# A change to a kernel

A Trainium2 kernel in Tile. Each change is traced through the code before it is run; then its result is given, and at the end why.

## The inputs

From the reference program:

~~~python
D_MODEL = 1024
BATCH = 1
SEQ = 512
DEPTH = 2
GROUP_WIDTH = D_MODEL // 4
MIX_WIDTH = 4 * GROUP_WIDTH
FOX_HEADS = 4
FOX_HEAD_DIM = GROUP_WIDTH // FOX_HEADS
Q_BLOCK = 128
GLA_HEADS = 4
GLA_DV = GROUP_WIDTH // GLA_HEADS
GLA_DK = GLA_DV // 2
GLA_GATE_RANK = 16
GLA_GATE_TAU = 16.0
GLA_CHUNK = 64
MLA_HEADS = 4
MLA_NOPE_DIM = 64
MLA_ROPE_DIM = 32
MLA_V_DIM = GROUP_WIDTH // MLA_HEADS
MLA_Q_LORA = 256
MLA_KV_LORA = 128
ROPE_THETA = 10000.0
SSM_D_INNER = GROUP_WIDTH
SSM_HEAD_DIM = 64
SSM_HEADS = SSM_D_INNER // SSM_HEAD_DIM
SSM_GROUPS = 2
SSM_STATE = 128
SSM_CONV = 4
SSM_CHUNK = 128
SSM_CONV_DIM = SSM_D_INNER + 2 * SSM_GROUPS * SSM_STATE
FFN_HIDDEN = -(-8 * D_MODEL // (3 * 256)) * 256
EPS = 1e-6
IN_COLS = sum(IN_SPLITS)
kernel_name = "hybrid_fox_gla_mla_ssd_block"
~~~

The reference program's inputs, by name, type and shape:

~~~text
x: float32 [1, 512, 1024]
positions: int32 [1, 512]
norm1: float32 [2, 1024]
w_in: float32 [2, 1024, 3000]
fox_f_bias: float32 [2, 4]
gla_gate_w2: float32 [2, 16, 128]
gla_gate_b: float32 [2, 128]
gla_out_norm: float32 [2, 64]
mla_q_norm: float32 [2, 256]
mla_w_uq: float32 [2, 256, 384]
mla_kv_norm: float32 [2, 128]
mla_w_ukv: float32 [2, 128, 512]
ssm_conv_w: float32 [2, 4, 768]
ssm_conv_b: float32 [2, 768]
ssm_dt_bias: float32 [2, 4]
ssm_A_log: float32 [2, 4]
ssm_D: float32 [2, 4]
ssm_norm: float32 [2, 256]
w_out: float32 [2, 1024, 1024]
norm2: float32 [2, 1024]
w_gate: float32 [2, 1024, 2816]
w_up: float32 [2, 1024, 2816]
w_down: float32 [2, 2816, 1024]
final_norm: float32 [1024]
~~~

## The kernel

This version passes the check below. Parts that the changes do not touch are left out, as marked.

~~~python
import numpy as np
import concourse.bass as bass
import concourse.tile as tile
from concourse import mybir
AF = mybir.ActivationFunctionType
ALU = mybir.AluOpType
F32 = mybir.dt.float32
F32R = mybir.dt.float32r
I32 = mybir.dt.int32
PSUM = bass.MemoryType.PSUM
P = 128
T = 512
NB = T // P
D = 1024
KC = D // P
HID = 2816
HC = HID // P
EPS = 1e-6
FQ, FK, FV, FF = 0, 256, 512, 768
GQ, GK, GV, GR, GG = 772, 900, 1028, 1284, 1540
MCQ, MCKV, MKR = 1556, 1812, 1940
SZ, SXBC, SDT = 1972, 2228, 2996
NEG = -1.0e30
TAU = 16.0
AHEAD = 2
LOOKAHEAD = 2
RATE_F, RATE_M = 2, 2
FRONT_COLS = (GR, GR + 128, SZ, SZ + 128) + tuple(SXBC + 128 * j for j in range(6))
RINGS = dict(a=8, b=8, l=8, m=4, gv=2, fv=2, gg=1, gq=1, as_=3, at=2, g=5, f=6)
ACT_SET = "natural_log_exp_and_others"
HID_PARTS = ((0, 8), (8, 15), (15, 22))
def on_pool(i):
    return False
def _rope_inv():
    return np.float32(10000.0) ** (-(np.arange(16, dtype=np.float32) / np.float32(16.0)))
def _consts():
    c = np.zeros((P, 2), np.float32)
    d = np.arange(P) % 32
    c[:, 0] = _rope_inv()[d % 16]
    c[:, 1] = np.where(d < 16, -1.0, 1.0)
    return c
def _pieces():
    full = 6.283185307179586476925286766559
    rest, out = full, []
    for bits in (8, 8, 8, 24):
        m, e = np.frexp(rest)
        q = np.floor(m * 2.0 ** bits) / 2.0 ** bits * 2.0 ** e
        out.append(float(np.float32(q)))
        rest = rest - out[-1]
    return out
def trunk(tc, I, out, depth=2, dbg=None):
    nc = tc.nc
    PE, V, S, G = nc.tensor, nc.vector, nc.scalar, nc.gpsimd
    def blk(i, n=P):
        return slice(i * n, (i + 1) * n)
    from contextlib import ExitStack
    with ExitStack() as es:
        pool = lambda name, bufs=1, **k: es.enter_context(tc.tile_pool(name=name, bufs=bufs, **k))
        cp = pool("const")
        xp = pool("resid")
        ap = pool("act", bufs=8)
        wp = pool("weights", bufs=3)
        sp = pool("small", bufs=1)
        mp = pool("mix", bufs=1)
        pj = pool("psum_proj", bufs=2, space=PSUM)
        pm = pool("psum_mix", bufs=4, space=PSUM)
        pa = pool("psum_acc", bufs=2, space=PSUM)
        def ps_proj(name):
            return pj.tile([P, T], F32, tag="pj", name=name)
        def ps_mix(name):
            return pm.tile([P, T], F32, tag="pm", name=name)
        def ps_acc(name):
            return pa.tile([P, T], F32, tag="pa", name=name)
        def tmp(tag, name, cols=T, dt=F32, parts=P):
            return mp.tile([parts, cols], dt, tag=tag, bufs=RINGS[tag], name=name)
        ones = cp.tile([P, P], F32, name="ones")
        V.memset(ones, 1.0)
        onec = ones[:, 0:1]
        ident = cp.tile([P, P], F32, name="ident")
        G.affine_select(ident, ones, pattern=[[-1, P]], compare_op=ALU.is_equal, fill=0.0, base=0,
                        channel_multiplier=1)
        tri = cp.tile([P, P], F32, name="tri")
        G.affine_select(tri, ones, pattern=[[1, P]], compare_op=ALU.is_ge, fill=0.0, base=0,
                        channel_multiplier=-1)
        zeros = tmp("f", "zeros", P)
        V.memset(zeros, 0.0)
        maskT = cp.tile([P, P], F32, name="maskT")
        G.affine_select(maskT, zeros, pattern=[[1, P]], compare_op=ALU.is_ge, fill=NEG, base=0,
                        channel_multiplier=-1)
        maskA = cp.tile([P, T], F32, name="maskA")
# ... lines 91 to 93 left out
        ones_h = cp.tile([P, P], F32, name="ones_h")
# ... lines 95 to 97 left out
        gmask = cp.tile([P, 64], I32, name="gmask")
        for half in range(2):
            V.tensor_copy(gmask[blk(half, 64)], tri[blk(half, 64), blk(half, 64)])
        restart = cp.tile([P, 8, 64], F32, name="restart")
        V.memset(restart, 1.0)
        V.memset(restart[:, :, 0:1], 0.0)
        sel = cp.tile([40, 4, P], F32R, name="sel")
        for h in range(4):
            V.tensor_tensor(sel[:, h, :], ident[0:40, 4 + h:5 + h].broadcast_to((40, P)),
                            ident[0:40, 36 + h:37 + h].broadcast_to((40, P)), op=ALU.add)
        S.preload_act_table_set(ACT_SET)
        xb = []
        for b in range(NB):
            xb.append([])
            for half in range(2):
                t = tmp("a", f"x_{b}_{half}")
                nc.sync.dma_start(t, I["x"][0, blk(b), blk(half, T)])
                xb[b].append(t)
        prow = tmp("f", "prow", P)
        V.memset(prow, 0.0)
        for src, r0, n in (("norm1", 0, 16), ("norm2", 16, 16)):
            nc.scalar.dma_start(prow[r0:r0 + n, :], I[src].rearrange("l (k p) -> (l k) p", p=P))
        nc.scalar.dma_start(prow[32:80, :], I["ssm_conv_w"].rearrange("l t (k p) -> (l t k) p", p=P))
        nc.scalar.dma_start(prow[80:92, :], I["ssm_conv_b"].rearrange("l (k p) -> (l k) p", p=P))
# ... lines 122 to 125 left out
        nc.scalar.dma_start(prow[104:112, :], I["final_norm"].rearrange("(k p) -> k p", p=P))
        for half in range(2):
            nc.scalar.dma_start(prow[112:114, blk(half, 64)], I["gla_out_norm"])
        bc = cp.tile([P, 2, 16], F32, name="bc")
        for i, nm in enumerate(("fox_f_bias", "ssm_dt_bias", "ssm_A_log", "ssm_D")):
            nc.gpsimd.dma_start(bc[:, :, 4 * i:4 * i + 4], I[nm].unsqueeze(0).broadcast_to((P, 2, 4)))
        posi = tmp("g", "posi", T, I32)
        nc.gpsimd.dma_start(posi, I["positions"].broadcast_to((P, T)))
        rc = cp.tile([P, 2], F32, name="rc")
        nc.gpsimd.dma_start(rc, I["rope_const"])
        pps = ps_mix("pps")
        PE.transpose(pps[:, 0:P], prow, ident)
        pc = cp.tile([P, P], F32, name="pc")
        V.tensor_copy(pc, pps[:, 0:P])
        col = lambda i: pc[:, i:i + 1]
        dcol = cp.tile([P, 2, 2], F32, name="dcol")
        for c in range(2):
# ... lines 143 to 145 left out
        gsgn = cp.tile([P, 8], F32, name="gsgn")
        V.memset(gsgn[:, 0:4], -1.0)
        V.memset(gsgn[:, 4:8], 1.0)
        gbias = cp.tile([P, 2, 8], F32, name="gbias")
        gfac = cp.tile([P, 2, 8], F32, name="gfac")
        V.tensor_tensor(gbias, bc[:, :, 0:8], gsgn.unsqueeze(1).broadcast_to((P, 2, 8)), op=ALU.mult)
        V.memset(gfac, -1.0)
        S.activation(gfac[:, :, 4:8], bc[:, :, 8:12], AF.Exp)
        V.tensor_scalar(gfac[:, :, 4:8], gfac[:, :, 4:8], -1.0, None, op0=ALU.mult)
        cs = cp.tile([P, T], F32, name="cs")
        def rope_tables():
            ang, kk, ab = tmp("g", "ang"), tmp("g", "kk"), tmp("g", "ab")
            V.tensor_copy(ang, posi)
            V.tensor_scalar(ang, ang, rc[:, 0:1], None, op0=ALU.mult)
            V.tensor_scalar(kk, ang, float(1.0 / (2.0 * np.pi)), 12582912.0, op0=ALU.mult, op1=ALU.add)
            V.tensor_scalar(kk, kk, -12582912.0, None, op0=ALU.add)
            for c in _pieces():
                V.scalar_tensor_tensor(ang, kk, -c, ang, op0=ALU.mult, op1=ALU.add)
            pi = float(np.nextafter(np.float32(np.pi), np.float32(0)))
            V.tensor_scalar(ang, ang, pi, -pi, op0=ALU.min, op1=ALU.max)
            V.scalar_tensor_tensor(ab, ang, -1.0, ang, op0=ALU.mult, op1=ALU.max)
            V.tensor_scalar(ab, ab, -1.0, float(np.pi / 2), op0=ALU.mult, op1=ALU.add)
            S.activation(cs[64:96], ab[64:96], AF.Sin)
            S.activation(cs[96:128], ang[96:128], AF.Sin)
            V.tensor_scalar(cs[96:128], cs[96:128], rc[96:128, 1:2], None, op0=ALU.mult)
            V.memset(cs[0:64], 1.0)
        class Weights:
            def __init__(self):
                self.queue, self.ready, self.n = [], [], 0
            def add(self, load, nk, ncol, pack=None):
                self.queue.append((load, nk, ncol, pack))
            def fetch(self):
                load, nk, ncol, pack = self.queue.pop(0)
                i, n = self.n, nk * ncol
                self.n += 1
                raw = wp.tile([P, 1024], F32, tag="wr", name=f"wr{i}")
                load(raw[:, :n].rearrange("p (k c) -> p k c", k=nk), raw)
                h = wp.tile([P, 1024], F32R, tag="wh", name=f"wh{i}")
                lo = wp.tile([P, 1024], F32R, tag="wl", name=f"wl{i}")
                if pack is None:
                    S.copy(h[:, :n], raw[:, :n])
                    E = G if on_pool(i) else V
                    E.tensor_tensor(lo[:, :n], raw[:, :n], h.bitcast(F32)[:, :n], op=ALU.subtract)
                else:
                    for dst, src in pack:
                        S.copy(dst(h), src(raw))
                        V.tensor_tensor(dst(lo), src(raw), dst(h.bitcast(F32)), op=ALU.subtract)
                    nk, ncol = pack_shape[nk, ncol]
                    n = nk * ncol
                self.ready.append(tuple(t[:, :n].rearrange("p (k c) -> p k c", k=nk) for t in (h, lo)))
            def get(self):
                while self.queue and len(self.ready) < AHEAD + 1:
                    self.fetch()
                return self.ready.pop(0)
        W = Weights()
        pack_shape = {(2, 384): (2, 512), (1, 512): (1, 512)}
        def add_block(*srcs):
            nk = sum(s.shape[0] for s in srcs) // P
            def load(v, raw):
                k = 0
                for s in srcs:
                    n = s.shape[0] // P
                    nc.sync.dma_start(v[:, k:k + n, :], s.rearrange("(k p) c -> p k c", p=P))
                    k += n
            W.add(load, nk, srcs[0].shape[1])
        def add_small(l):
            def load(v, raw):
                G.memset(raw, 0.0)
                w = I["w_in"][l].rearrange("(k p) c -> p k c", p=P)
                for dst, src, n in ((0, FF, 4), (4, SDT, 4), (32, GG, 16), (64, MKR, 32), (96, MKR + 16, 16),
                                    (112, MKR, 16)):
                    nc.sync.dma_start(v[:, :, dst:dst + n], w[:, :, src:src + n])
            W.add(load, KC, P)
        def add_mla(l):
            v8 = lambda t, n: t[:, :8 * n].rearrange("p (k c) -> p k c", k=8)
            cut = lambda a, n, w: (lambda t: v8(t, w)[:, :, a:a + n])
            W.add(lambda v, raw: nc.sync.dma_start(v, I["mla_w_uq"][l].rearrange("(k p) c -> p k c", p=P)), 2, 384,
                  [(cut(d0, n, 128), cut(s0, n, 96)) for d0, s0, n in ((0, 0, 96), (96, 80, 16), (112, 64, 16))])
            dst = lambda i: (lambda t: t[:, blk(i, 256)].rearrange("p (h c) -> p h c", h=4))
            src = lambda i: (lambda t: t[:, :512].rearrange("p (h c) -> p h c", h=4)[:, :, blk(i, 64)])
            W.add(lambda v, raw: nc.sync.dma_start(raw[:, :512], I["mla_w_ukv"][l]), 1, 512,
                  [(dst(i), src(i)) for i in range(2)])
        def layer_weights(l):
            win, wout = I["w_in"][l], I["w_out"][l]
            cols = lambda c0: add_block(win[:, c0:c0 + P])
            add_small(l)
            for c0 in FRONT_COLS + (GQ, GK):
                cols(c0)
            tok = lambda c0: (add_block(win[0:512, c0:c0 + 256]), add_block(win[512:1024, c0:c0 + 256]))
            tok(GV)
            for c0 in (MCKV, MCQ, MCQ + P, FK, FQ):
                cols(c0)
            tok(FV)
            cols(FK + P)
            cols(FQ + P)
            add_mla(l)
            for i in range(4):
                add_block(wout[768:1024, blk(i, 256)], wout[256:512, blk(i, 256)])
            for r0 in (0, 512):
                for i in range(2):
                    add_block(wout[r0:r0 + 256, blk(i, 512)])
            for j0, j1 in HID_PARTS:
                for j in range(j0, j1):
                    add_block(I["w_gate"][l][:, blk(j)])
                    add_block(I["w_up"][l][:, blk(j)])
                for m in range(KC):
                    add_block(I["w_down"][l, j0 * P:j1 * P, blk(m)])
        for l in range(depth):
            layer_weights(l)
        def prod(ps, w, act, c0=0):
            wh, wl = w
            n = len(act)
            for k, (ah, al) in enumerate(act):
                PE.matmul(ps, lhsT=wh[:, k, c0:c0 + P], rhs=ah, start=k == 0, stop=False)
                PE.matmul(ps, lhsT=wl[:, k, c0:c0 + P], rhs=ah, start=False, stop=False)
                PE.matmul(ps, lhsT=wh[:, k, c0:c0 + P], rhs=al, start=False, stop=k == n - 1)
        def prod_tok(ps, parts, b):
            n = len(parts)
            for k, ((ah, al), wh, wl) in enumerate(parts):
                PE.matmul(ps, lhsT=ah[:, blk(b)], rhs=wh, start=k == 0, stop=False)
                PE.matmul(ps, lhsT=ah[:, blk(b)], rhs=wl, start=False, stop=False)
                PE.matmul(ps, lhsT=al[:, blk(b)], rhs=wh, start=False, stop=k == n - 1)
        def rsqrt(ps, n, tag, name, r=None):
            v, t = tmp(tag, f"{name}v"), tmp(tag, f"{name}t")
            r = tmp(tag, f"{name}r") if r is None else r
            V.tensor_scalar(v, ps, 1.0 / n, EPS, op0=ALU.mult, op1=ALU.add)
            S.activation(t, v, AF.Ln)
            S.activation(r, t, AF.Exp, scale=-0.5)
            S.activation(t, r, AF.Square)
            V.scalar_tensor_tensor(v, t, -0.5, v, op0=ALU.mult, op1=ALU.mult)
            V.scalar_tensor_tensor(r, v, 1.5, r, op0=ALU.add, op1=ALU.mult)
            return r
        class Norm:
            def __init__(self, g0, name, final=False):
                self.g0, self.name, self.final, self.act = g0, name, final, []
            def chunk(self, k):
                name, g = self.name, col(self.g0 + k)
                ah = ap.tile([P, T], F32 if self.final else F32R, tag="ah", name=f"{name}h{k}")
                S.activation(ah, xT[k], AF.Copy, scale=g)
                if not self.final:
                    al = ap.tile([P, T], F32R, tag="al", name=f"{name}l{k}")
                    V.scalar_tensor_tensor(al, xT[k], g, ah.bitcast(F32), op0=ALU.mult, op1=ALU.subtract)
                    ah = (ah, al)
                self.act.append(ah)
                if k == 0:
                    self.acc = sp.tile([P, T], F32, tag="nacc", name=f"{name}acc")
                    S.activation(self.acc, xT[k], AF.Square)
                else:
                    sq = tmp("f", f"{name}q{k}")
                    S.activation(sq, xT[k], AF.Square)
                    G.tensor_tensor(self.acc, self.acc, sq, op=ALU.add)
            def finish(self):
                ps = ps_mix(f"{self.name}ms")
                PE.matmul(ps, lhsT=ones, rhs=self.acc, start=True, stop=True)
                r = sp.tile([P, T], F32, tag="rn", name=f"{self.name}r")
                return self.act, rsqrt(ps, D, "f", self.name, r)
        def token_column(r, name):
            pr = ps_mix(f"{name}p")
            for b in range(NB):
                PE.matmul(pr[:, b:b + 1], lhsT=r[0:1, blk(b)], rhs=onec[0:1], start=True, stop=True)
            c = sp.tile([P, 4], F32, tag="rcol", name=name)
            V.tensor_copy(c, pr[:, 0:4])
            return c
        def mix_tile(name):
            return tmp("m", f"{name}mix")
        def mix_operand(src, name):
            h = ap.tile([P, T], F32R, tag="ah", name=f"{name}mh")
            lo = ap.tile([P, T], F32R, tag="al", name=f"{name}ml")
            S.copy(h, src)
            V.tensor_tensor(lo, src, h.bitcast(F32), op=ALU.subtract)
            return h, lo
        def joint_gates(l, sm, res):
            ps = ps_mix(f"jg{l}")
            for b in range(NB):
                PE.transpose(ps[:, 8 * b:8 * b + 8], sm[0:8, blk(b)], ident[0:8, 0:8])
            j = lambda nm: sp.tile([P, 4, 8], F32, tag=f"j{nm}", name=f"j{nm}{l}")
            f2 = lambda t: t.rearrange("p b c -> p (b c)")
            bcast = lambda t: t.unsqueeze(1).broadcast_to((P, 4, 8))
            y, e, s, s2, p, spl, a, csum, tot = (j(n) for n in ("y", "e", "s", "q", "p", "sp", "a", "cs", "tot"))
            V.tensor_tensor(y, ps[:, 0:32].rearrange("p (b c) -> p b c", b=4), bcast(gsgn), op=ALU.mult)
            V.tensor_tensor(y, y, bcast(gbias[:, l, :]), op=ALU.add)
            V.scalar_tensor_tensor(e, y, -1.0, y, op0=ALU.mult, op1=ALU.max)
            S.activation(e, e, AF.Exp, scale=-1.0)
            V.tensor_scalar(s, e, 2.0, None, op0=ALU.add)
            V.reciprocal(s, s)
            V.tensor_tensor(s, e, s, op=ALU.mult)
            V.tensor_tensor(s2, s, s, op=ALU.mult)
            V.tensor_scalar(p, s2, 2.0 / 17, None, op0=ALU.mult)
            for k in range(7, 0, -1):
                V.scalar_tensor_tensor(p, p, 2.0 / (2 * k + 1), s2, op0=ALU.add, op1=ALU.mult)
            V.scalar_tensor_tensor(p, p, 2.0, s, op0=ALU.add, op1=ALU.mult)
            V.scalar_tensor_tensor(spl, y, 0.0, p, op0=ALU.max, op1=ALU.add)
            V.tensor_tensor(a, spl, bcast(gfac[:, l, :]), op=ALU.mult)
            yield
            pc_ = ps_mix(f"jc{l}")
            PE.matmul(pc_[:, 0:32], lhsT=tri, rhs=f2(a), start=True, stop=True)
            PE.matmul(pc_[:, 32:64], lhsT=ones, rhs=f2(a), start=True, stop=True)
            V.tensor_copy(f2(csum), pc_[:, 0:32])
            V.tensor_copy(f2(tot), pc_[:, 32:64])
            pre = sp.tile([P, 3, 4], F32, tag="jpre", name=f"jpre{l}")
            V.tensor_copy(pre[:, 0, :], tot[:, 0, 0:4])
            for b in (1, 2):
                V.tensor_tensor(pre[:, b, :], pre[:, b - 1, :], tot[:, b, 0:4], op=ALU.add)
            V.tensor_tensor(csum[:, 1:4, 0:4], csum[:, 1:4, 0:4], pre, op=ALU.add)
            yield
            pr = ps_mix(f"jr{l}")
            for b in range(NB):
                PE.transpose(pr[0:8, blk(b)], csum[:, b, :], ident)
            rows = sm[0:8]
            S.copy(rows, pr[0:8, :])
            rr = sp.tile([40, T], F32R, tag="jrr", name=f"jrr{l}")
            V.memset(rr.bitcast(F32), 0.0)
            V.tensor_copy(rr[0:8], rows)
            V.tensor_tensor(rr[32:40], rows, rr.bitcast(F32)[0:8], op=ALU.subtract)
            ncs = sp.tile([P, 4, 4], F32, tag="jn", name=f"jn{l}")
            V.tensor_scalar(ncs, csum[:, :, 4:8], -1.0, None, op0=ALU.mult)
            dec = sp.tile([P, 4, 4], F32, tag="jd", name=f"jd{l}")
            V.tensor_tensor(dec, ncs, tot[:, :, 4:8], op=ALU.add)
            res.update(rows=rows, rr=rr, spl=spl, ncs=ncs, dec=dec, tot=tot)
        def ssm(l, fr, g_, res):
# ... lines 366 to 369 left out
            etot = sp.tile([P, 4, 4], F32, tag="jet", name=f"jet{l}")
# ... lines 371 to 443 left out
        def gla_gate(l, sm, res):
            w2 = sp.tile([48, P], F32, tag="w2", name=f"w2{l}")
            nc.gpsimd.dma_start(w2[32:48], I["gla_gate_w2"][l])
            pg = ps_mix(f"gg{l}")
            PE.matmul(pg, lhsT=w2[32:48], rhs=sm[32:48, :], start=True, stop=True)
            b2 = col(92 + l)
            mn, e = tmp("g", f"gmn{l}"), tmp("g", f"ge{l}")
            V.tensor_scalar(mn, pg, b2, 0.0, op0=ALU.add, op1=ALU.min)
            S.activation(e, pg, AF.Abs, bias=b2)
            S.activation(e, e, AF.Exp, scale=-1.0)
            S.activation(e, e, AF.Ln, bias=onec)
            G.tensor_tensor(mn, mn, e, op=ALU.subtract)
            yield
            Gc = tmp("gg", f"gG{l}")
            V.tensor_tensor_scan(Gc, restart.rearrange("p c t -> p (c t)"), mn, 0.0, op0=ALU.mult, op1=ALU.add)
            res.append(Gc)
        def gla(l, q, k, v, rg, Gc, res):
# ... lines 461 to 469 left out
            eg = sp.tile([P, 8], F32, tag="geg", name=f"geg{l}")
# ... lines 471 to 487 left out
            def roles(h):
                qs, ks = (tmp("b", f"{nm}{l}_{h}", parts=96) for nm in ("gqs", "gks"))
                a = 32 * h
                first = lambda t, a: c8(t[a:a + 32])[:, :, 0:32]
                second = lambda t, a: c8(t[a:a + 32])[:, :, 32:64]
                for t, src, ed, half in ((qs, q, eqd, second), (ks, k, ekd, first)):
                    G.memset(t, 0.0)
                    V.tensor_tensor(half(t, 0), half(src, a), half(e32, a), op=ALU.mult)
                    V.tensor_tensor(first(t, 32), first(src, a), first(ed, a), op=ALU.mult)
                    V.tensor_tensor(second(t, 64), second(src, a), second(ed, a), op=ALU.mult)
                return qs, ks
            st = [None]
            for c in range(7):
# ... lines 501 to 505 left out
                s = mp.tile([P, 64], F32, tag=f"gst{c}", name=f"gst{l}_{c}")
# ... lines 507 to 548 left out
        def attention(l, nm, kd, qh, kh, v, res):
            def front(h, qb):
                n, u = (qb + 1) * P, f"{nm}{l}_{h}_{qb}"
                ps = ps_mix(f"s{u}")
                PE.matmul(ps[:, :n], lhsT=qh[h][:kd, blk(qb)], rhs=kh[h][:kd, :n], start=True, stop=True)
                s = tmp("as_", f"as{u}")
                mx = sp.tile([P, 2], F32, tag="amx", bufs=8, name=f"mx{u}")
                V.tensor_tensor_reduce(s[:, :n], ps[:, :n], maskA[:, T - n:], 1.0, 3.0e38, ALU.add, ALU.min,
                                       accum_out=mx[:, 0:1])
                S.activation(s[:, :n], s[:, :n], AF.Exp, scale=-1.0, bias=mx[:, 0:1], accum_out=mx[:, 1:2])
                V.reciprocal(mx[:, 1:2], mx[:, 1:2])
                V.tensor_scalar(s[:, :n], s[:, :n], mx[:, 1:2], None, op0=ALU.mult)
                return s
            def back(h, qb, s, o):
                n, u = (qb + 1) * P, f"{nm}{l}_{h}_{qb}"
                pt = ps_mix(f"pt{u}")
                for kb in range(qb + 1):
                    PE.transpose(pt[:, blk(kb)], s[:, blk(kb)], ident)
                t = tmp("at", f"at{u}")
                S.copy(t[:, :n], pt[:, :n])
                for kb in range(qb + 1):
                    PE.matmul(o[blk(h % 2, 64), blk(qb)], lhsT=v[kb // 2][:, blk(4 * (kb % 2) + h, 64)],
                              rhs=t[:, blk(kb)], start=False, stop=kb == qb, skip_group_check=True)
            blocks = [(h, qb) for h in range(4) for qb in range(NB)]
            o, held = None, []
            for i in range(len(blocks) + LOOKAHEAD):
                if i < len(blocks):
                    held.append(front(*blocks[i]))
                if i >= LOOKAHEAD:
                    h, qb = blocks[i - LOOKAHEAD]
                    if (h % 2, qb) == (0, 0):
                        o = ps_acc(f"{nm}o{l}_{h // 2}")
                        V.memset(o, 0.0)
                    back(h, qb, held.pop(0), o)
                    if (h % 2, qb) == (1, NB - 1):
                        res.append(mix_operand(o, f"{nm}{l}_{h // 2}"))
                yield
        def latents(l, cq, ckv, res):
            for nm, chunks, g0 in (("k", [ckv], 98 + l), ("q", cq, 94 + 2 * l)):
# ... lines 588 to 592 left out
                if len(sqs) == 2:
                    G.tensor_tensor(sqs[0], sqs[0], sqs[1], op=ALU.add)
                ps = ps_mix(f"mn{nm}{l}")
                PE.matmul(ps, lhsT=ones, rhs=sqs[0], start=True, stop=True)
                rn = rsqrt(ps, P * len(chunks), "f", f"mr{nm}{l}")
                parts = []
                for i, c in enumerate(chunks):
                    V.scalar_tensor_tensor(c, c, col(g0 + i), rn, op0=ALU.mult, op1=ALU.mult)
                    h = tmp("l", f"m{nm}h{l}_{i}", dt=F32R)
                    lo = tmp("l", f"m{nm}l{l}_{i}", dt=F32R)
                    S.copy(h, c)
                    V.tensor_tensor(lo, c, h.bitcast(F32), op=ALU.subtract)
                    parts.append((h, lo))
                res[nm] = parts
                yield
        class Runner:
            def __init__(self):
                self.act = []
            def start(self, gen, rate=1):
                self.act.append((gen, rate))
            def step(self):
                for item in list(self.act):
                    for _ in range(item[1]):
                        if next(item[0], self) is self:
                            self.act.remove(item)
                            break
            def drain(self, *gens):
                while any(g in [a[0] for a in self.act] for g in gens):
                    self.step()
        R = Runner()
        xT = [xp.tile([P, T], F32, name=f"xT{k}") for k in range(KC)]
        norm = Norm(0, "n1_0")
        for k in range(KC):
            ps = ps_proj(f"xt_{k}")
            for b in range(NB):
                PE.transpose(ps[:, blk(b)], xb[b][k // 4][:, blk(k % 4)], ident)
            if k % 2:
                S.copy(xT[k], ps)
            else:
                V.tensor_copy(xT[k], ps)
            norm.chunk(k)
        for l in range(depth):
            act, r = norm.finish()
            ps = ps_proj(f"sm{l}")
            prod(ps, W.get(), act)
            sm = sp.tile([P, T], F32, tag="sm", name=f"sm{l}")
            V.tensor_tensor(sm, ps, r, op=ALU.mult)
            gates = {}
            R.start(joint_gates(l, sm, gates))
            R.step()
            rcol = token_column(r, f"rcol{l}")
            rg, fr = [], []
            for j in range(10):
                ps = ps_proj(f"ft{l}_{j}")
                prod(ps, W.get(), act)
                a = tmp("f", f"fa{l}_{j}")
                if j < 4:
                    V.tensor_tensor(a, ps, r, op=ALU.mult)
                else:
                    c = tmp("f", f"cv{l}_{j}")
                    V.tensor_tensor(c, ps, r, op=ALU.mult)
                    wc = lambda t: col(32 + l * 24 + t * 6 + j - 4)
                    S.activation(a, c, AF.Identity, scale=wc(3), bias=col(80 + l * 6 + j - 4))
                    for n in (1, 2, 3):
                        V.scalar_tensor_tensor(a[:, n:], c[:, :T - n], wc(3 - n), a[:, n:], op0=ALU.mult, op1=ALU.add)
                o = tmp("b" if j < 2 else "a", f"fo{l}_{j}")
                silu = S.activation(o, a, AF.Silu)
                (rg if j < 2 else fr).append(o)
                if l == 0 and j == 1:
                    rope_tables()
                R.step()
            with tc.issue_after(silu.ins):
                S.preload_act_table_set(ACT_SET)
            mix_a = {"s": [], "g": []}
            Gl = []
            R.start(gla_gate(l, sm, Gl))
            R.start(ssm(l, fr, gates, mix_a["s"]), 2)
            R.step()
            def plain(tag, name, scale=1.0):
                ps = ps_proj(f"{name}{l}")
                prod(ps, W.get(), act)
                t = tmp(tag, f"{name}t{l}")
                V.scalar_tensor_tensor(t, ps, scale, r, op0=ALU.mult, op1=ALU.mult)
                R.step()
                return t
            def tokens(tag):
                v = [tmp(tag, f"{tag}{l}_{i}") for i in range(2)]
                ws = [W.get(), W.get()]
                parts = [(act[k], ws[k // 4][0][:, k % 4, :], ws[k // 4][1][:, k % 4, :]) for k in range(KC)]
                for b in range(NB):
                    ps = ps_proj(f"{tag}p{l}_{b}")[:, 0:256]
                    prod_tok(ps, parts, b)
                    S.activation(v[b // 2][:, blk(b % 2, 256)], ps, AF.Copy, scale=rcol[:, b:b + 1])
                    if b % 2:
                        R.step()
                return v
            gq = plain("b", "gq", 32.0 ** -0.5)
            gk = plain("b", "gk")
            gv = tokens("gv")
            R.start(gla(l, gq, gk, gv, rg, Gl[0], mix_a["g"]), 2)
            ckv = plain("f", "mckv")
            cq = [plain("f", f"mcq{c}") for c in range(2)]
# ... lines 695 to 719 left out
            for hd in range(4):
# ... lines 721 to 723 left out
                V.scalar_tensor_tensor(t, ps, -(96.0 ** -0.5), cs, op0=ALU.mult, op1=ALU.mult)
                mqh.append(t)
                if hd % 2:
                    R.step()
            wk = W.get()
            mkh = [tmp("b", f"mkh{l}_{hd}") for hd in range(4)]
            for c in range(2):
                ps = ps_proj(f"uk{l}_{c}")
                prod(ps, wk, lat["k"], c0=c * P)
                S.copy(mkh[2 * c][0:64], ps[0:64])
                last = V.tensor_copy(mkh[2 * c + 1][0:64], ps[64:128])
            R.step()
            x, x2 = tmp("f", f"mrx{l}"), tmp("f", f"mrx2{l}")
            V.tensor_tensor(x[64:128], sm[64:128], cs[64:128], op=ALU.mult)
            S.copy(x2[64:96], x[96:128])
            with tc.issue_after(last.ins):
                V.tensor_tensor(mkh[0][64:96], x[64:96], x2[64:96], op=ALU.add)
            V.tensor_copy(mkh[0][96:128], mkh[0][64:96])
            for hd in range(1, 4):
                V.tensor_copy(mkh[hd][64:128], mkh[0][64:128])
            mv = [tmp("l", f"mv{l}_{i}") for i in range(2)]
            for b in range(NB):
                ps = ps_proj(f"uv{l}_{b}")[:, 0:256]
                prod_tok(ps, [(lat["k"][0], wk[0][:, 0, 256:512], wk[1][:, 0, 256:512])], b)
                S.copy(mv[b // 2][:, blk(b % 2, 256)], ps)
            R.step()
            g_m = attention(l, "m", P, mqh, mkh, mv, mix_m)
            R.start(g_m, RATE_M)
            norm = Norm(16 + l * 8, f"n2_{l}")
            ops = [mix_operand(t, f"mo{l}_{i}") for i, t in enumerate(mix_a["s"] + mix_a["g"])]
            for i in range(4):
                w = W.get()
                for c in range(2):
                    m = 2 * i + c
                    ps = ps_proj(f"oa{l}_{m}")
                    prod(ps, w, ops, c0=c * P)
                    V.tensor_tensor(xT[m], xT[m], ps, op=ALU.add)
                    R.step()
            for nm, ops in (("f", mix_f), ("m", mix_m)):
                if nm == "m":
                    R.drain(g_m)
                for i in range(2):
                    w = W.get()
                    for c in range(4):
                        m = 4 * i + c
                        ps = ps_proj(f"o{nm}{l}_{m}")
                        prod(ps, w, ops, c0=c * P)
                        V.tensor_tensor(xT[m], xT[m], ps, op=ALU.add)
                        R.step()
                        if nm == "m":
                            norm.chunk(m)
            act, r = norm.finish()
            last_layer = l == depth - 1
            norm = Norm(104, "nf", final=True) if last_layer else Norm((l + 1) * 8, f"n1_{l + 1}")
            for j0, j1 in HID_PARTS:
                us = []
                for j in range(j0, j1):
                    pg = ps_proj(f"g{l}_{j}")
                    prod(pg, W.get(), act)
                    t, s = tmp("f", f"ft{l}_{j}"), tmp("f", f"fs{l}_{j}")
                    V.tensor_tensor(t, pg, r, op=ALU.mult)
                    silu = S.activation(s, t, AF.Silu)
                    G.tensor_tensor(s, s, r, op=ALU.mult)
                    pu = ps_proj(f"u{l}_{j}")
                    prod(pu, W.get(), act)
                    V.tensor_tensor(t, pu, s, op=ALU.mult)
                    uh = tmp("a", f"uh{l}_{j}", dt=F32R)
                    ul = tmp("b", f"ul{l}_{j}", dt=F32R)
                    S.copy(uh, t)
                    V.tensor_tensor(ul, t, uh.bitcast(F32), op=ALU.subtract)
                    us.append((uh, ul))
                if j1 == HC:
                    with tc.issue_after(silu.ins):
                        S.preload_act_table_set(ACT_SET)
                for m in range(KC):
                    ps = ps_proj(f"d{l}_{j0}_{m}")
                    prod(ps, W.get(), us)
                    V.tensor_tensor(xT[m], xT[m], ps, op=ALU.add)
                    if j1 == HC:
                        norm.chunk(m)
        xg, r = norm.finish()
        rcol = token_column(r, "frcol")
        for b in range(NB):
            for half in range(2):
                ps = ps_proj(f"fo{b}_{half}")
                for k in range(4):
                    PE.transpose(ps[:, blk(k)], xg[4 * half + k][:, blk(b)], ident)
                o = tmp("g", f"foo{b}_{half}")
                if half:
                    V.tensor_scalar(o, ps, rcol[:, b:b + 1], None, op0=ALU.mult)
                else:
                    S.activation(o, ps, AF.Copy, scale=rcol[:, b:b + 1])
                nc.sync.dma_start(out[0, blk(b), half * 512:half * 512 + 512], o)
_INS = ["x", "positions", "norm1", "w_in", "fox_f_bias", "gla_gate_w2", "gla_gate_b", "gla_out_norm",
        "mla_q_norm", "mla_w_uq", "mla_kv_norm", "mla_w_ukv", "ssm_conv_w", "ssm_conv_b", "ssm_dt_bias",
        "ssm_A_log", "ssm_D", "ssm_norm", "w_out", "norm2", "w_gate", "w_up", "w_down", "final_norm"]
def kernel(**inputs):
    import concourse.bacc as bacc
    from concourse.bass_utils import run_bass_kernel_spmd
    nc = bacc.Bacc("TRN2", target_bir_lowering=False, num_devices=1)
    arrays = {f"in_{n}_dram": np.ascontiguousarray(inputs[n]) for n in _INS}
    arrays["in_rope_const_dram"] = _consts()
    I = {}
    for n in _INS + ["rope_const"]:
        a = arrays[f"in_{n}_dram"]
        I[n] = nc.dram_tensor(f"in_{n}_dram", a.shape, mybir.dt.from_np(a.dtype), kind="ExternalInput").ap()
    out = nc.dram_tensor("out_0_dram", (1, T, D), F32, kind="ExternalOutput").ap()
    with tile.TileContext(nc) as tc:
        trunk(tc, I, out)
    r = run_bass_kernel_spmd(nc, [arrays], core_ids=[0])
    return r.results[0]["out_0_dram"]
~~~

## The check

Each version is built for the chip and then run in the instruction-level simulator with its race detector on. The run must end, and the outputs must be finite and agree with the reference within bounds. A version can fail by a data race, a semaphore race, a deadlock, NaN or inf, wrong values, a read of memory that it has not written, or a refusal by the build. The simulator fills memory that was never written with NaN and refuses most reads of bytes that still belong to an earlier tile. Tile gives a tile its slot at its first write; tiles of one tag take their slots in the order in which the code first writes them, while other ready work may be reordered; a deadlock over slots is found when the kernel is built.

## Change 1, to the kernel above

~~~diff
--- before.py
+++ after.py
@@ -62,6 +62,7 @@
         wp = pool("weights", bufs=3)
         sp = pool("small", bufs=1)
         mp = pool("mix", bufs=1)
+        dp = pool("dram", space=bass.MemoryType.DRAM)
         pj = pool("psum_proj", bufs=2, space=PSUM)
         pm = pool("psum_mix", bufs=4, space=PSUM)
         pa = pool("psum_acc", bufs=2, space=PSUM)
@@ -106,13 +107,12 @@
             V.tensor_tensor(sel[:, h, :], ident[0:40, 4 + h:5 + h].broadcast_to((40, P)),
                             ident[0:40, 36 + h:37 + h].broadcast_to((40, P)), op=ALU.add)
         S.preload_act_table_set(ACT_SET)
-        xb = []
-        for b in range(NB):
-            xb.append([])
-            for half in range(2):
+        xb = [[], []]
+        for half in range(2):
+            for b in range(NB):
                 t = tmp("a", f"x_{b}_{half}")
                 nc.sync.dma_start(t, I["x"][0, blk(b), blk(half, T)])
-                xb[b].append(t)
+                xb[half].append(t)
         prow = tmp("f", "prow", P)
         V.memset(prow, 0.0)
         for src, r0, n in (("norm1", 0, 16), ("norm2", 16, 16)):
@@ -129,10 +129,7 @@
         bc = cp.tile([P, 2, 16], F32, name="bc")
         for i, nm in enumerate(("fox_f_bias", "ssm_dt_bias", "ssm_A_log", "ssm_D")):
             nc.gpsimd.dma_start(bc[:, :, 4 * i:4 * i + 4], I[nm].unsqueeze(0).broadcast_to((P, 2, 4)))
-        posi = tmp("g", "posi", T, I32)
-        nc.gpsimd.dma_start(posi, I["positions"].broadcast_to((P, T)))
         rc = cp.tile([P, 2], F32, name="rc")
-        nc.gpsimd.dma_start(rc, I["rope_const"])
         pps = ps_mix("pps")
         PE.transpose(pps[:, 0:P], prow, ident)
         pc = cp.tile([P, P], F32, name="pc")
@@ -155,6 +152,9 @@
         cs = cp.tile([P, T], F32, name="cs")
         def rope_tables():
             ang, kk, ab = tmp("g", "ang"), tmp("g", "kk"), tmp("g", "ab")
+            posi = tmp("g", "posi", T, I32)
+            nc.gpsimd.dma_start(posi, I["positions"].broadcast_to((P, T)))
+            nc.gpsimd.dma_start(rc, I["rope_const"])
             V.tensor_copy(ang, posi)
             V.tensor_scalar(ang, ang, rc[:, 0:1], None, op0=ALU.mult)
             V.tensor_scalar(kk, ang, float(1.0 / (2.0 * np.pi)), 12582912.0, op0=ALU.mult, op1=ALU.add)
@@ -193,9 +193,11 @@
                     nk, ncol = pack_shape[nk, ncol]
                     n = nk * ncol
                 self.ready.append(tuple(t[:, :n].rearrange("p (k c) -> p k c", k=nk) for t in (h, lo)))
+            def prefetch(self, n):
+                while self.queue and len(self.ready) < n:
+                    self.fetch()
             def get(self):
-                while self.queue and len(self.ready) < AHEAD + 1:
-                    self.fetch()
+                self.prefetch(AHEAD + 1)
                 return self.ready.pop(0)
         W = Weights()
         pack_shape = {(2, 384): (2, 512), (1, 512): (1, 512)}
@@ -228,8 +230,9 @@
         def layer_weights(l):
             win, wout = I["w_in"][l], I["w_out"][l]
             cols = lambda c0: add_block(win[:, c0:c0 + P])
+            cols(FRONT_COLS[0])
             add_small(l)
-            for c0 in FRONT_COLS + (GQ, GK):
+            for c0 in FRONT_COLS[1:] + (GQ, GK):
                 cols(c0)
             tok = lambda c0: (add_block(win[0:512, c0:c0 + 256]), add_block(win[512:1024, c0:c0 + 256]))
             tok(GV)
@@ -258,7 +261,8 @@
             for k, (ah, al) in enumerate(act):
                 PE.matmul(ps, lhsT=wh[:, k, c0:c0 + P], rhs=ah, start=k == 0, stop=False)
                 PE.matmul(ps, lhsT=wl[:, k, c0:c0 + P], rhs=ah, start=False, stop=False)
-                PE.matmul(ps, lhsT=wh[:, k, c0:c0 + P], rhs=al, start=False, stop=k == n - 1)
+                last = PE.matmul(ps, lhsT=wh[:, k, c0:c0 + P], rhs=al, start=False, stop=k == n - 1)
+            return last
         def prod_tok(ps, parts, b):
             n = len(parts)
             for k, ((ah, al), wh, wl) in enumerate(parts):
@@ -276,36 +280,36 @@
             V.scalar_tensor_tensor(r, v, 1.5, r, op0=ALU.add, op1=ALU.mult)
             return r
         class Norm:
-            def __init__(self, g0, name, final=False):
-                self.g0, self.name, self.final, self.act = g0, name, final, []
+            def __init__(self, g0, name, on_pe=False):
+                self.g0, self.name, self.on_pe, self.act = g0, name, on_pe, []
             def chunk(self, k):
                 name, g = self.name, col(self.g0 + k)
-                ah = ap.tile([P, T], F32 if self.final else F32R, tag="ah", name=f"{name}h{k}")
+                ah = ap.tile([P, T], F32R, tag="ah", name=f"{name}h{k}")
+                al = ap.tile([P, T], F32R, tag="al", name=f"{name}l{k}")
                 S.activation(ah, xT[k], AF.Copy, scale=g)
-                if not self.final:
-                    al = ap.tile([P, T], F32R, tag="al", name=f"{name}l{k}")
-                    V.scalar_tensor_tensor(al, xT[k], g, ah.bitcast(F32), op0=ALU.mult, op1=ALU.subtract)
-                    ah = (ah, al)
-                self.act.append(ah)
-                if k == 0:
-                    self.acc = sp.tile([P, T], F32, tag="nacc", name=f"{name}acc")
+                V.scalar_tensor_tensor(al, xT[k], g, ah.bitcast(F32), op0=ALU.mult, op1=ALU.subtract)
+                self.act.append((ah, al))
+                self.square(k)
+            def square(self, k):
+                if self.on_pe:
+                    sq = tmp("f", f"{self.name}q{k}")
+                    G.tensor_tensor(sq, xT[k], xT[k], op=ALU.mult)
+                    if k == 0:
+                        self.ps = ps_mix(f"{self.name}ms")
+                    PE.matmul(self.ps, lhsT=ones, rhs=sq, start=k == 0, stop=k == KC - 1)
+                elif k == 0:
+                    self.acc = sp.tile([P, T], F32, tag="nacc", name=f"{self.name}acc")
                     S.activation(self.acc, xT[k], AF.Square)
                 else:
-                    sq = tmp("f", f"{name}q{k}")
+                    sq = tmp("f", f"{self.name}q{k}")
                     S.activation(sq, xT[k], AF.Square)
-                    G.tensor_tensor(self.acc, self.acc, sq, op=ALU.add)
-            def finish(self):
-                ps = ps_mix(f"{self.name}ms")
-                PE.matmul(ps, lhsT=ones, rhs=self.acc, start=True, stop=True)
-                r = sp.tile([P, T], F32, tag="rn", name=f"{self.name}r")
-                return self.act, rsqrt(ps, D, "f", self.name, r)
-        def token_column(r, name):
-            pr = ps_mix(f"{name}p")
-            for b in range(NB):
-                PE.matmul(pr[:, b:b + 1], lhsT=r[0:1, blk(b)], rhs=onec[0:1], start=True, stop=True)
-            c = sp.tile([P, 4], F32, tag="rcol", name=name)
-            V.tensor_copy(c, pr[:, 0:4])
-            return c
+                    (V if k == KC - 1 else G).tensor_tensor(self.acc, self.acc, sq, op=ALU.add)
+            def factor(self, after):
+                if not self.on_pe:
+                    self.ps = ps_mix(f"{self.name}ms")
+                    with tc.issue_after(after.ins):
+                        PE.matmul(self.ps, lhsT=ones, rhs=self.acc, start=True, stop=True)
+                return rsqrt(self.ps, D, "f", self.name, sp.tile([P, T], F32, tag="rn", name=f"{self.name}r"))
         def mix_tile(name):
             return tmp("m", f"{name}mix")
         def mix_operand(src, name):
@@ -621,30 +625,33 @@
                     self.step()
         R = Runner()
         xT = [xp.tile([P, T], F32, name=f"xT{k}") for k in range(KC)]
-        norm = Norm(0, "n1_0")
+        W.prefetch(2)
+        norm = Norm(0, "n1_0", on_pe=True)
         for k in range(KC):
             ps = ps_proj(f"xt_{k}")
             for b in range(NB):
-                PE.transpose(ps[:, blk(b)], xb[b][k // 4][:, blk(k % 4)], ident)
-            if k % 2:
-                S.copy(xT[k], ps)
-            else:
-                V.tensor_copy(xT[k], ps)
+                PE.transpose(ps[:, blk(b)], xb[k // 4][b][:, blk(k % 4)], ident)
+            V.tensor_copy(xT[k], ps)
             norm.chunk(k)
         for l in range(depth):
-            act, r = norm.finish()
+            act = norm.act
+            ps0 = ps_mix(f"ft{l}_0")
+            r = norm.factor(prod(ps0, W.get(), act))
+            rd = dp.tile([1, T], F32, tag="rd", name=f"rd{l}")
+            nc.gpsimd.dma_start(rd, r[0:1])
+            rcol = sp.tile([P, 4], F32, tag="rcol", name=f"rcol{l}")
+            nc.gpsimd.dma_start(rcol, rd.rearrange("o (b p) -> p (o b)", p=P))
             ps = ps_proj(f"sm{l}")
             prod(ps, W.get(), act)
             sm = sp.tile([P, T], F32, tag="sm", name=f"sm{l}")
             V.tensor_tensor(sm, ps, r, op=ALU.mult)
             gates = {}
             R.start(joint_gates(l, sm, gates))
-            R.step()
-            rcol = token_column(r, f"rcol{l}")
             rg, fr = [], []
             for j in range(10):
-                ps = ps_proj(f"ft{l}_{j}")
-                prod(ps, W.get(), act)
+                ps = ps_proj(f"ft{l}_{j}") if j else ps0
+                if j:
+                    prod(ps, W.get(), act)
                 a = tmp("f", f"fa{l}_{j}")
                 if j < 4:
                     V.tensor_tensor(a, ps, r, op=ALU.mult)
@@ -665,8 +672,14 @@
                 S.preload_act_table_set(ACT_SET)
             mix_a = {"s": [], "g": []}
             Gl = []
-            R.start(gla_gate(l, sm, Gl))
-            R.start(ssm(l, fr, gates, mix_a["s"]), 2)
+            def behind(gen):
+                for i in range(99):
+                    with tc.issue_after(silu.ins):
+                        if next(gen, gen) is gen:
+                            return
+                    yield
+            R.start(behind(gla_gate(l, sm, Gl)))
+            R.start(behind(ssm(l, fr, gates, mix_a["s"])), 2)
             R.step()
             def plain(tag, name, scale=1.0):
                 ps = ps_proj(f"{name}{l}")
@@ -749,7 +762,7 @@
             R.step()
             g_m = attention(l, "m", P, mqh, mkh, mv, mix_m)
             R.start(g_m, RATE_M)
-            norm = Norm(16 + l * 8, f"n2_{l}")
+            norm2 = Norm(16 + l * 8, f"n2_{l}")
             ops = [mix_operand(t, f"mo{l}_{i}") for i, t in enumerate(mix_a["s"] + mix_a["g"])]
             for i in range(4):
                 w = W.get()
@@ -771,24 +784,26 @@
                         V.tensor_tensor(xT[m], xT[m], ps, op=ALU.add)
                         R.step()
                         if nm == "m":
-                            norm.chunk(m)
-            act, r = norm.finish()
+                            norm2.chunk(m)
+            act = norm.act
             last_layer = l == depth - 1
-            norm = Norm(104, "nf", final=True) if last_layer else Norm((l + 1) * 8, f"n1_{l + 1}")
+            norm = None if last_layer else Norm((l + 1) * 8, f"n1_{l + 1}")
+            n2, r = norm2, None
             for j0, j1 in HID_PARTS:
                 us = []
                 for j in range(j0, j1):
                     pg = ps_proj(f"g{l}_{j}")
-                    prod(pg, W.get(), act)
+                    last = prod(pg, W.get(), act)
+                    if r is None:
+                        r = n2.factor(last)
                     t, s = tmp("f", f"ft{l}_{j}"), tmp("f", f"fs{l}_{j}")
                     V.tensor_tensor(t, pg, r, op=ALU.mult)
                     silu = S.activation(s, t, AF.Silu)
                     G.tensor_tensor(s, s, r, op=ALU.mult)
-                    pu = ps_proj(f"u{l}_{j}")
+                    pu = ps_mix(f"u{l}_{j}")
                     prod(pu, W.get(), act)
                     V.tensor_tensor(t, pu, s, op=ALU.mult)
-                    uh = tmp("a", f"uh{l}_{j}", dt=F32R)
-                    ul = tmp("b", f"ul{l}_{j}", dt=F32R)
+                    uh, ul = tmp("a", f"uh{l}_{j}", dt=F32R), tmp("b", f"ul{l}_{j}", dt=F32R)
                     S.copy(uh, t)
                     V.tensor_tensor(ul, t, uh.bitcast(F32), op=ALU.subtract)
                     us.append((uh, ul))
@@ -799,21 +814,43 @@
                     ps = ps_proj(f"d{l}_{j0}_{m}")
                     prod(ps, W.get(), us)
                     V.tensor_tensor(xT[m], xT[m], ps, op=ALU.add)
-                    if j1 == HC:
+                    if j1 < HC:
+                        continue
+                    if not last_layer:
                         norm.chunk(m)
-        xg, r = norm.finish()
-        rcol = token_column(r, "frcol")
+                        continue
+                    if m == 0:
+                        fin = Norm(104, "nf")
+                        outs = [[ps_mix(f"fo{b}_0") for b in range(NB)], [ps_acc(f"fo{b}_1") for b in range(2)]]
+                    xg = ap.tile([P, T], F32, tag="ah", name=f"xg{m}")
+                    V.tensor_scalar(xg, xT[m], col(104 + m), None, op0=ALU.mult)
+                    fin.act.append(xg)
+                    fin.square(m)
+                    for b, ps in enumerate(outs[m // 4]):
+                        PE.transpose(ps[:, blk(m % 4)], xg[:, blk(b)], ident)
+        ps = ps_proj("fms")
         for b in range(NB):
-            for half in range(2):
-                ps = ps_proj(f"fo{b}_{half}")
-                for k in range(4):
-                    PE.transpose(ps[:, blk(k)], xg[4 * half + k][:, blk(b)], ident)
+            PE.matmul(ps[:, b:b + 1], lhsT=fin.acc[:, blk(b)], rhs=onec, start=True, stop=True)
+        v, t, rcol = (sp.tile([P, 4], F32, name=f"f{n}") for n in "vtr")
+        V.tensor_scalar(v, ps[:, 0:4], 1.0 / D, EPS, op0=ALU.mult, op1=ALU.add)
+        S.activation(t, v, AF.Ln)
+        S.activation(rcol, t, AF.Exp, scale=-0.5)
+        V.tensor_tensor(t, rcol, rcol, op=ALU.mult)
+        V.scalar_tensor_tensor(v, t, -0.5, v, op0=ALU.mult, op1=ALU.mult)
+        V.scalar_tensor_tensor(rcol, v, 1.5, rcol, op0=ALU.add, op1=ALU.mult)
+        for b in (2, 3):
+            ps = ps_proj(f"fo{b}_1")
+            for k in range(4):
+                PE.transpose(ps[:, blk(k)], fin.act[4 + k][:, blk(b)], ident)
+            outs[1].append(ps)
+        for half in range(2):
+            for b in range(NB):
                 o = tmp("g", f"foo{b}_{half}")
-                if half:
-                    V.tensor_scalar(o, ps, rcol[:, b:b + 1], None, op0=ALU.mult)
+                if b % 2:
+                    V.tensor_scalar(o, outs[half][b], rcol[:, b:b + 1], None, op0=ALU.mult)
                 else:
-                    S.activation(o, ps, AF.Copy, scale=rcol[:, b:b + 1])
-                nc.sync.dma_start(out[0, blk(b), half * 512:half * 512 + 512], o)
+                    S.activation(o, outs[half][b], AF.Copy, scale=rcol[:, b:b + 1])
+                nc.sync.dma_start(out[0, blk(b), blk(half, T)], o)
 _INS = ["x", "positions", "norm1", "w_in", "fox_f_bias", "gla_gate_w2", "gla_gate_b", "gla_out_norm",
         "mla_q_norm", "mla_w_uq", "mla_kv_norm", "mla_w_ukv", "ssm_conv_w", "ssm_conv_b", "ssm_dt_bias",
         "ssm_A_log", "ssm_D", "ssm_norm", "w_out", "norm2", "w_gate", "w_up", "w_down", "final_norm"]
~~~

### Trace

1. The diff, hunk by hunk.
   - A DRAM pool `dp` is added.
   - The `x` loads become half-major, still eight `a` tiles in a ring of 8.
   - `posi` (tag `g`) and the DMA into `rc` move into `rope_tables`.
   - `Weights.prefetch` is split out of `get`.
   - `FRONT_COLS[0]` is queued ahead of `add_small`.
   - `prod` returns its last matmul.
   - `Norm` loses `final` and `finish`, and gains `on_pe`, `square` and `factor` (tags `ah`, `al`, `f`, `nacc`, `pm`, `rn`). `token_column` goes.
   - Start of layer: `ps0` in `pm`, and `rcol` by way of DRAM tile `rd`.
   - `behind` wraps two generators.
   - `norm2` replaces `norm` for the second norm, followed by `act = norm.act`.
   - `pu` moves to `pm`. The tail is rebuilt around `outs`, `fin` and a small `rcol`.

2. `x` loads: `xb[half].append(t)` gives `xb[half][b]`, and the reader uses `xb[k // 4][b][:, blk(k % 4)]`. For k=0 that is half 0, columns 0 to 127; for k=5, half 1, columns 128 to 255; for k=7, half 1, columns 384 to 511. The indices agree with the loads.

3. `rope_tables`: is `posi` or `rc` read before it is filled? Both DMAs are written ahead of `V.tensor_copy(ang, posi)`, and the printed readers of `rc` all sit in this function. Tag `g` then holds `posi`, `ang`, `kk`, `ab`: four tiles in a ring of 5. Nothing is read unfilled.

4. Weight order: the queue starts GR, small, GR+128. The consumers are `prod(ps0, W.get(), act)`, then `sm`, then j=1 to 9 under `if j:`. The sequence matches. `W.prefetch(2)` fills two of the three `wr`/`wh`/`wl` slots; the first `get` brings `ready` to three and pops one, so three slots suffice.

5. First norm on PE: `G.tensor_tensor(sq, xT[k], xT[k], op=ALU.mult)` touches SBUF only, so GpSimd is legal. The eight matmuls into `n1_0ms` run start at k=0 and stop at k=7. Can a transpose in between clear that bank's bits? The transposes go to `pj`, another bank; the PSUM page of the Trainium skill limits the clearing to the bank written. The sum stays whole.

6. Start of layer: `ps0` is held in `pm` until `V.tensor_tensor(a, ps, r)` at j=0. The first step of `joint_gates` now comes at the end of j=0, so `jg0` follows that read in code. `pm` has four slots and sees `n1_0ms`, `ft0_0`, `jg0`; there is room. `rd` is written by one DMA and read by the next. The Trainium skill's DMA page says two DMAs need a completion wait between them, and Tile derives that from the access to the tile `rd`. Element p + 128b lands at `rcol[p, b]`, which is the layout `tokens` reads.

7. `behind`: the `with` closes before each `yield`, so the edge does not leak into other code. It points at `silu` of j=9, which waits for none of the wrapped instructions in the printed lines. The inner bodies of `ssm` are partly left out.

8. Second norm: which object owns `act` in the feed-forward part? The new lines are `norm2 = Norm(16 + l * 8, ...)`, `norm2.chunk(m)`, then `act = norm.act`. No printed line between the start of the layer and this one rebinds `norm`; in the earlier version `norm = Norm(16 + l * 8, ...)` did so. In layer 0 `norm` is therefore still `n1_0`, and `act` is the list of `n1_0h0..7` and `n1_0l0..7`. `norm2.act` is filled and never read by `prod`. Only `norm2.acc` is used, through `n2.factor(last)`.

9. Effect on slots. `ap` has `bufs=8`, so tag `ah` has eight slots, filled by `n1_0h0` to `n1_0h7`. The ninth `ah` tile is a mix operand: at the latest `mix_operand(t, f"mo0_0")`, whose first write is `S.copy(h, src)`. It needs a slot of an `n1_0h` tile. A tile is released only after all its accessors, and these tiles are now also read by `prod(pg, W.get(), act)` and `prod(pu, W.get(), act)` for j = 0 to 21.

10. Could those gate and up matmuls run early and free the slots? Their activations are ready, but their weights are not. `wh` has three slots, first written in code order. Before the first `w_gate` tile the queue holds four `oa` blocks and four more `wout` blocks. The fourth tile after `oa` block 0 already needs that block's slot, which is freed by `prod(ps, w, ops, c0=c * P)`. That product reads `ops`, the mix operands still waiting for an `ah` slot.

11. The ring closes: `mo0_0` write → release of `n1_0h0` → last up product at j=21 → its weight tile in `wh` → `wout` products → `ops` → `mo0_0`. If Fox operands come first as ninth tile, the same ring holds through `mix_f`. Tag `al` has the same shape. The feed-forward parts add another link, since j=8 needs `us` consumed and `xT` updated in order. No reordering by the scheduler opens it, as every link is data or slot order.

12. Step 8 read by itself suggests wrong values, since the feed-forward would use un-updated first-norm activations. That needs a run that reaches the end, and step 11 prevents it.

13. Remaining places. `nacc` and `rn` have one slot each: `n2_0` is read by `factor` before `n1_1` writes, so they rotate properly. In the tail, `outs` takes four `pm` and two `pa` banks, and the later tiles use `pj`; `fin.acc[:, blk(b)]` as `lhsT` with `onec` gives [128, 1] per block. `rcol` there is written by the `Exp` before its readers. Nothing further stands out.

14. Weighing: the stale `act = norm.act` is certain on every schedule and is met as a slot cycle while the kernel is built, before any value is computed. The forecast is a deadlock over the `ah`/`al` slots against the weight ring; wrong values would be the second face of the same fault.

Verdict before the run: it deadlocks (chance of passing: 3 in 100).

### Result

The version deadlocked.

~~~text
DeadlockException: Deadlock detected!
Tile mo0_0_2274 (needed by I-2275, InstMemset from kernel.py::585) is waiting for a slot of tag 'pa' of pool 'psum_acc' (bufs=2); all of that tag's slots are held by fo0_0_1882, fo0_1_2113.
Tile f0_0mh_2070 (needed by I-2072, InstTensorCopy from kernel.py::318) is waiting for a slot of tag 'ah' of pool 'act' (bufs=8); all of that tag's slots are held by n1_0h0_203, n1_0h1_217, n1_0h2_230, n1_0h3_243, n1_0h4_256, n1_0h5_269, n1_0h6_282, n1_0h7_295.
Tile wh29_2299 (needed by I-2301, InstTensorCopy from kernel.py::186) is waiting for a slot of tag 'wh' of pool 'weights' (bufs=3); all of that tag's slots are held by wh26_1907, wh27_2014, wh28_2154.
Tile wr32_2621 (needed by I-2622, InstDMACopy from kernel.py::210) is waiting for a slot of tag 'wr' of pool 'weights' (bufs=3); all of that tag's slots are held by wr29_2296, wr30_2419, wr31_2523.
Tile atf0_3_2_2321 (needed by I-2322, InstTensorCopy from kernel.py::572) is waiting for a slot of tag 'at' of pool 'mix' (bufs=2); all of that tag's slots are held by atm0_0_0_2278, atm0_0_1_2292.
Tile sm0_1_2_2391 (needed by I-2392, InstMatmult from kernel.py::557) is waiting for a slot of tag 'pm' of pool 'psum_mix' (bufs=4); all of that tag's slots are held by ptf0_3_2_2317, ptf0_3_3_2326, ptm0_0_2_2349, ptm0_0_3_2366.
If the tiles on a line above must be live at the same time, raise bufs= for their tag or give some of them another tag.
  line 868, in kernel: with tile.TileContext(nc) as tc:
~~~

## Trying a fix

Steps 8 to 11 found it: `act = norm.act` keeps `n1_0h0_203` to `n1_0h7_295` live, so `f0_0mh_2070`, the Fox case of step 11, gets none of the 8 `ah` slots. The feed-forward must read `norm2.act`; the start-of-layer line is right.

~~~diff
--- before.py
+++ after.py
@@ -786,5 +786,5 @@
                         if nm == "m":
                             norm2.chunk(m)
-            act = norm.act
+            act = norm2.act
             last_layer = l == depth - 1
             norm = None if last_layer else Norm((l + 1) * 8, f"n1_{l + 1}")
~~~

The last readers of `n1_0h*` and `n1_0l*` become the layer's own projections, so the `ah` and `al` slots come free for `f0_0mh` and the weight ring moves on. The feed-forward reads updated activations. The patch adds no tile. What remains is a second fault that the deadlock hid: the DRAM round trip for `rcol`, the edges of `behind`, or the rebuilt tail with four `pm` and two `pa` banks. All recount cleanly, so passing is likely. Chance of passing: 88 in 100.

The patched version passed the check.

The pass bears out the cause that steps 8 to 11 give: with `act = norm2.act` the build finishes, the simulated run ends and the outputs agree with the reference; the patched version was not run on a chip. The patch cures the fault for the check and gives up no part of the change. The DRAM round trip, `behind` and the rebuilt tail passed together with the rest, so none of them is proven alone.

## Why change 1 failed

Two rules meet here: a tile is released only after all its accesses, and tiles of one tag are first written in code order. Before the change, `norm = Norm(16 + l * 8, f"n2_{l}")` rebound the name ahead of `act, r = norm.finish()`, so the feed-forward products read the second norm's operands and the first norm's tiles had their last readers before that.

On a chip. The build stops while the instructions are being ordered, so no program exists and nothing reaches a chip.

The trace in hindsight. Step 8 decided it, with steps 9 to 11 building the cycle. Step 10 is false in "The fourth tile after `oa` block 0 already needs that block's slot": with three `wh` slots it is the third tile after, and the message agrees, `wh29` waiting while `wh26` (block 0) is held. The cycle is unaffected. Steps 12 and 14 expect wrong values from the stale list as well; no run tested that, since the build stopped first, and the feed-forward part of the patched version no longer reads that list. Step 7 left `ssm` open; the patched version, with the same `behind` wrapping, closes that doubt for this check.

To carry over. When an object that was rebound under one name is given a second name, check every later read of the old name, and count which ring slots a stale read keeps alive past the next first write of that tag.
